# A change to a kernel

A Trainium2 kernel in raw Bass. Each change is traced through the code before it is run; then its result is given, and at the end why.

## The inputs

From the reference program:

~~~python
D_MODEL = 1024
BATCH = 1
SEQ = 1024
DEPTH = 1
N_META = 16
NORM_EPS = 1e-6
RWKV_HEADS = 16
RWKV_HEAD_DIM = 64
RWKV_WIDTH = RWKV_HEADS * RWKV_HEAD_DIM
DECAY_LORA = 64
AAA_LORA = 64
GATE_LORA = 128
RWKV_GN_EPS = 64e-5
RWKV_COLS = 3 * RWKV_WIDTH + DECAY_LORA + AAA_LORA + GATE_LORA
DIFF_HEADS = 8
DIFF_HEAD_DIM = 64
DIFF_V_DIM = 2 * DIFF_HEAD_DIM
DIFF_QK_WIDTH = DIFF_HEADS * 2 * DIFF_HEAD_DIM
DIFF_V_WIDTH = DIFF_HEADS * DIFF_V_DIM
DIFF_COLS = 2 * DIFF_QK_WIDTH + DIFF_V_WIDTH
ROPE_THETA = 500000.0
ROPE_DIM = DIFF_HEAD_DIM // 4
Q_BLOCK = 128
GATE_COLS = 2 * D_MODEL
IN_COLS = RWKV_COLS + DIFF_COLS + GATE_COLS
N_GROUPS = 4
EXPERTS_PER_GROUP = 8
N_EXPERTS = N_GROUPS * EXPERTS_PER_GROUP
TOP_K = 2
EXPERT_FF = 512
MOE_BLOCK = 128
kernel_name = 'hybrid_rwkv7_diffattn_hmoe'
~~~

The reference program's inputs, by name, type and shape:

~~~text
x: float32 [1, 1024, 1024]
meta_tokens: float32 [16, 1024]
norm1_w: float32 [1, 1024]
w_in: float32 [1, 1024, 8448]
rwkv_mu: float32 [1, 3328]
rwkv_w0: float32 [1, 1024]
rwkv_w2: float32 [1, 64, 1024]
rwkv_a0: float32 [1, 1024]
rwkv_a2: float32 [1, 64, 1024]
rwkv_g2: float32 [1, 128, 1024]
rwkv_k_k: float32 [1, 1024]
rwkv_k_a: float32 [1, 1024]
rwkv_r_k: float32 [1, 16, 64]
rwkv_ln_w: float32 [1, 1024]
rwkv_ln_b: float32 [1, 1024]
q_norm_w: float32 [1, 64]
k_norm_w: float32 [1, 64]
lambda_q1: float32 [1, 64]
lambda_k1: float32 [1, 64]
lambda_q2: float32 [1, 64]
lambda_k2: float32 [1, 64]
diff_subln_w: float32 [1, 128]
w_branch_rwkv: float32 [1, 1024, 1024]
w_branch_diff: float32 [1, 1024, 1024]
w_out: float32 [1, 1024, 1024]
norm2_w: float32 [1, 1024]
router_group_w: float32 [1, 1024, 4]
router_group_b: float32 [1, 4]
router_expert_w: float32 [1, 1024, 32]
router_expert_b: float32 [1, 32]
expert_w_gate: float32 [1, 32, 1024, 512]
expert_w_up: float32 [1, 32, 1024, 512]
expert_w_down: float32 [1, 32, 512, 1024]
~~~

## The kernel

This version passes the check below. Parts that the changes do not touch are left out, as marked.

~~~python
import math
from contextlib import ExitStack
import numpy as np
import concourse.bass as bass
from concourse import mybir
F32 = mybir.dt.float32
F32R = mybir.dt.float32r
I32 = mybir.dt.int32
BF16 = mybir.dt.bfloat16
U32 = mybir.dt.uint32
ALU = mybir.AluOpType
ACT = mybir.ActivationFunctionType
AX = mybir.AxisListType
META, SEQ, D = 16, 1024, 1024
T = META + SEQ
TT = 104
NT = T // TT
KD = D // 128
# ... lines 19 to 21 left out
RWKV_COLS = 3 * D + LW + LA + LG
RT = RWKV_COLS // 128
GT = 2 * D // 128
DH, DD = 8, 64
DIFF_COL = RWKV_COLS
GATE_COL = RWKV_COLS + 3 * D
ROPE, THETA = DD // 4, 500000.0
OPEN = 16
# ... lines 30 to 34 left out
    def __init__(self, eng, sem, start=0):
        self.eng, self.sem, self.n = eng, sem, start
    def __call__(self, ins):
        self.n += 1
        ins.then_inc(self.sem, 1)
        self.eng.wait_ge(self.sem, self.n + OPEN)
def scope(nc, st):
    def sb(name, shape, dt=F32):
        return st.enter_context(nc.sbuf_tensor(name, shape, dt))
    def ps(name, shape):
        return st.enter_context(nc.psum_tensor(name, shape, F32))
    sems = []
    def sem(name, first=OPEN):
# ... lines 48 to 56 stand in the diff
    return sb, ps, sem, begin
def constants(nc, c):
    with ExitStack() as st:
        sb, ps, sem, begin = scope(nc, st)
        zeroed = sem("ident_zeroed")
        block = begin()
        @block.gpsimd
        def _(pool):
            nc.gpsimd.memset(c.eps[:], EPS).then_inc(zeroed, 1)
            nc.gpsimd.memset(c.ident[:], 0.0).then_inc(zeroed, 1)
            pool.wait_ge(zeroed, 2 + OPEN)
            nc.gpsimd.affine_select(out=c.ident[:], in_=c.ident[:], compare_op=ALU.not_equal, fill=1.0,
                                    base=0, pattern=[[-1, 128]], channel_multiplier=1).then_inc(zeroed, 1)
            pool.wait_ge(zeroed, 3 + OPEN)
def norm1(nc, c):
    with ExitStack() as st:
        sb, ps, sem, begin = scope(nc, st)
        h = sb("n1_h", [TT, NT, D])
        sq = sb("n1_sq", [TT, D])
# ... lines 76 to 78 left out
        w = sb("n1_w", [TT, D])
        pt = ps("n1_pt", [128, 4, 2, 512])
        w_in = sem("n1_w_in")
        h_in = [sem(f"n1_h_in{t}") for t in range(NT)]
# ... lines 83 to 85 left out
        block = begin()
        here = lambda t: slice(t * TT, (t + 1) * TT)
        @block.gpsimd
        def _(pool):
            for x in (c.uH, c.uL):
                nc.gpsimd.memset(x[:, :, T:TP].bitcast(F32), 0.0).then_inc(padded, 1)
            pool.wait_ge(padded, 2 + OPEN)
# ... lines 93 to 95 left out
        def _(sp):
            sp.dma_start(h[0:META, 0, :], c.meta_tokens).then_inc(h_in[0], 16)
            sp.dma_start(h[META:TT, 0, :], c.x[0, 0:TT - META, :]).then_inc(h_in[0], 16)
            sp.dma_start(w[:], c.norm1_w.to_broadcast([TT, D])).then_inc(w_in, 16)
            for t in range(1, NT):
                sp.dma_start(h[:, t, :], c.x[0, t * TT - META:(t + 1) * TT - META, :]).then_inc(h_in[t], 16)
        @block.scalar
        def _(act):
            def spread(t):
                act.wait_ge(h_in[t], (32 if t == 0 else 16) + OPEN)
                nc.scalar.activation(sq[:], h[:, t, :], ACT.Square, accum_out=ms[:, t:t + 1]).then_inc(sq_done, 1)
                act.wait_ge(sq_done, t + 1 + OPEN)
                nc.scalar.activation(rs[:, t:t + 1], ms[:, t:t + 1], ACT.Sqrt, bias=c.eps[0:TT, :], scale=1.0 / D).then_inc(rs_done, 1)
            spread(0)
            spread(1)
            for t in range(NT):
                if t + 2 < NT:
                    spread(t + 2)
                act.wait_ge(t_done, t + 1 + OPEN)
                nc.scalar.copy(wide(c.uH, t), turned(t)).then_inc(high, 1)
        @block.vector
        def _(dve):
            def normed(t):
                dve.wait_ge(rs_done, t + 1 + OPEN)
                nc.vector.reciprocal(ri[:, t:t + 1], rs[:, t:t + 1]).then_inc(ri_done, 1)
                dve.wait_ge(ri_done, t + 1 + OPEN)
                nc.vector.scalar_tensor_tensor(out=h[:, t, :], in0=h[:, t, :], scalar=ri[:, t:t + 1], in1=w[:],
                                               op0=ALU.mult, op1=ALU.mult).then_inc(u_done, 1)
            dve.wait_ge(w_in, 16 + OPEN)
            normed(0)
            normed(1)
            for t in range(NT):
                if t + 2 < NT:
                    normed(t + 2)
                dve.wait_ge(high, t + 1 + OPEN)
                nc.vector.tensor_tensor(wide(c.uL, t), turned(t), wide(c.uH, t), ALU.subtract).then_inc(low, 1)
            dve.wait_ge(low, NT + OPEN)
        @block.tensor
        def _(pe):
            for t in range(NT):
                pe.wait_ge(u_done, t + 1 + OPEN)
                if t >= 4:
                    pe.wait_ge(low, t - 3 + OPEN)
                for k in range(KD):
                    last = nc.tensor.transpose(pt[:, t % 4, k // 4, (k % 4) * TT:(k % 4 + 1) * TT],
                                               h[:, t, k::KD], c.ident[0:TT, 0:TT])
                last.then_inc(t_done, 1)
# ... lines 143 to 147 left out
def project_recurrent(nc, c):
    with ExitStack() as st:
        sb, ps, sem, begin = scope(nc, st)
# ... lines 151 to 183 left out
        zero = sb("pf_zero", [SLOTS, D])
# ... lines 185 to 192 left out
        zeroed, cleared, head_in = sem("pf_zeroed"), sem("pf_cleared"), sem("pf_head_in")
# ... lines 194 to 202 left out
        block = begin()
        half = lambda h: slice(64 * h, 64 * h + 64)
# ... lines 205 to 223 left out
        def _(pool):
            tt = nc.gpsimd.tensor_tensor
            nc.gpsimd.memset(zero[:], 0.0).then_inc(zeroed, 1)
            for p in range(NF):
                pool.wait_ge(prep_act, ac(p, "Pi"))
                pool.wait_ge(prep_dve, dv(p, "kp"))
                tt(kh[:], kp[:], Pi[:], ALU.mult).then_inc(prep_pool, 1)
                pool.wait_ge(prep_dve, dv(p, "kk"))
                pool.wait_ge(wide_read["wa"], 6 * p + 6 + OPEN)
                if p > 0:
                    pool.wait_ge(stored[BHAT], 16 * p + OPEN)
                tt(b_[:], kk[:], a[:, p % 2, :], ALU.mult).then_inc(prep_pool, 1)
                pool.wait_ge(prep_pool, po(p, "b"))
                tt(b_[:], b_[:], Pi[:], ALU.mult).then_inc(prep_pool, 1)
        @block.sync
        def _(sp):
# ... lines 240 to 264 left out
            for j, src in enumerate((mu[:, 0:D], mu[:, D:2 * D], mu[:, 2 * D:3 * D], c.rwkv_w0, c.rwkv_a0,
# ... lines 266 to 268 left out
            sp.dma_start(rows_[NF * NP:NF * NP + 2, :], row(mu[:, 3 * D:RWKV_COLS])).then_inc(consts, 16)
            load_lora(0)
            load_lora(1)
            for n in range(2, NTILE + 1):
                if n == 8:
                    sp.wait_ge(zeroed, 1 + OPEN)
                    for x in range(NE, NBLK):
                        sp.dma_start(c.yD[x * SLOTS:(x + 1) * SLOTS, :], zero[:]).then_inc(cleared, 16)
# ... lines 277 to 290 left out
            sp.wait_ge(cleared, 16 * OVER + OPEN)
# ... lines 292 to 295 left out
        def _(pe):
            def wide_piece(kind, p, j):
# ... lines 298 to 314 left out
                elif kind == "wa":
# ... lines 316 to 324 left out
                    for h in range(2):
                        last = mm(wide[:, h, 0:hi - lo_], wa[half(h), p % 2, :], lo[half(h), 0, lo_:hi], start=True, stop=True)
# ... lines 327 to 337 left out
            def multiply(n):
# ... lines 339 to 343 left out
                for k in range(KD):
                    for j, (ww, uu) in enumerate(((wH, c.uH), (wH, c.uL), (wL, c.uH))):
# ... lines 346 to 367 left out
        def _(act):
# ... lines 369 to 377 left out
            def decay_and_rate(p):
                for j, (lo_, hi) in enumerate(PIECES):
# ... lines 380 to 407 left out
            def gate(p):
                for j, (lo_, hi) in enumerate(PIECES):
# ... lines 410 to 422 left out
            for n in range(NTILE):
# ... lines 424 to 438 left out
                elif j == 1:
                    roots(p, (2,))
                    gate(p)
# ... lines 442 to 444 left out
        def _(dve):
# ... lines 446 to 510 left out
            for h in range(2):
                nc.vector.memset(ones[half(h), half(h)], 1.0).then_inc(made, 1)
# ... lines 513 to 549 left out
def project_heads(nc, c):
    NB = 2 * D // 512
    G = 512 // DD
    with ExitStack() as st:
        sb, ps, sem, begin = scope(nc, st)
# ... lines 555 to 589 left out
        block = begin()
        w_v = c.w_in.rearrange("o (p k) f -> p (o k) f", k=KD)
        U = 2 * NT
# ... lines 593 to 595 left out
        def _(sp):
            for j, src in enumerate((c.q_norm_w, c.k_norm_w)):
                sp.dma_start(nw[:, j, :], src.to_broadcast([TT, DD])).then_inc(tables, 16)
            sp.dma_start(cos[:], c.rope_cos).then_inc(tables, 16)
            sp.dma_start(sin[:], c.rope_sin).then_inc(tables, 16)
            with sp.Fori(0, NB + 1) as i:
                sp.wait_ge(low, KD * i + KD + OPEN)
                sp.dma_start(w[:], w_v[:, :, bass.ds(i * 512 + DIFF_COL + 512, 512)]).then_inc(w_ready, 16)
        def multiply(pe, b, t, slot, blk=None):
            for k in range(KD):
                if blk is not None:
                    pe.wait_ge(low, KD * blk + k + 1 + OPEN)
                for j, (uu, ww) in enumerate(((c.uH, wH), (c.uH, wL), (c.uL, wH))):
# ... lines 609 to 619 left out
        def _(pe):
            def turn(i, u):
                pe.wait_ge(roped, U * i + u + 1 + OPEN)
                pe.wait_ge(staged, U * i + u - 1 + OPEN) if u >= 2 else pe.wait_ge(staged, U * i + OPEN)
                for k in range(4):
                    last = nc.tensor.transpose(tp[:, u % 2, k * TT:(k + 1) * TT],
                                               qn[:, u % 2, k * 128:(k + 1) * 128], c.ident[0:TT, 0:TT])
                last.then_inc(turned, 1)
            with pe.Fori(0, NI) as i:
                for u in range(U):
                    b, t = divmod(u, NT)
                    pe.wait_ge(normed, U * i + u - 1 + OPEN) if u >= 2 else pe.wait_ge(normed, U * i + OPEN)
                    multiply(pe, b, t, u % 2, 2 * i + b if t == 0 else None)
                    if u >= 1:
                        turn(i, u - 1)
                turn(i, U - 1)
            pe.wait_ge(normed, QK + OPEN)
            for u in range(U):
                b, t = divmod(u, NT)
                if u >= 2:
                    pe.wait_ge(v_copied, u - 1 + OPEN)
                multiply(pe, b, t, u % 2, 2 * NI + b if t == 0 else None)
        @block.scalar
        def _(act):
            def stage(i, u):
# ... lines 645 to 650 left out
                if t == NT - 1:
                    act.wait_ge(staged, U * i + u + 1 + OPEN)
                    act.dma_start(c.qkT[bass.ds(8 * i + 4 * b, 4)].rearrange("k p t -> p k t"),
# ... lines 654 to 656 left out
            with act.Fori(0, NI) as i:
# ... lines 658 to 685 left out
        def _(dve):
# ... lines 687 to 691 left out
            for part in range(2):
                with dve.Fori(part * (NI // 2), (part + 1) * (NI // 2)) as i:
# ... lines 694 to 716 left out
        def _(pool):
            pool.wait_ge(tables, 64 + OPEN)
            with pool.Fori(0, NI) as i:
                ch = Chain(pool, rope_step, 3 * U * i)
                for u in range(U):
                    b, t = divmod(u, NT)
                    pool.wait_ge(normed, U * i + u + 1 + OPEN)
                    q3 = qn[:, u % 2, :].rearrange("p (g d) -> p g d", g=G)
                    h = ROPE // 2
                    cs = cos[:, t, :].unsqueeze(1).to_broadcast([TT, G, ROPE])
                    sn = sin[:, t, :].unsqueeze(1).to_broadcast([TT, G, ROPE])
                    ch(nc.gpsimd.tensor_tensor(ra[:], q3[:, :, 0:ROPE], cs, ALU.mult))
                    ch(nc.gpsimd.tensor_tensor(rb[:, :, 0:h], q3[:, :, h:ROPE], sn[:, :, 0:h], ALU.mult))
                    ch(nc.gpsimd.tensor_tensor(rb[:, :, h:ROPE], q3[:, :, 0:h], sn[:, :, h:ROPE], ALU.mult))
                    nc.gpsimd.tensor_tensor(q3[:, :, 0:ROPE], ra[:], rb[:], ALU.add).then_inc(roped, 1)
                    pool.wait_ge(roped, U * i + u + 1 + OPEN)
def attention(nc, c):
    with ExitStack() as st:
        sb, ps, sem, begin = scope(nc, st)
# ... lines 736 to 780 left out
        block = begin()
        NU = DH * NS
        NG2 = 2 * GT
# ... lines 784 to 800 left out
        def _(sp):
            def load_w(g):
                if g >= 2:
                    sp.wait_ge(gw_low, g - 1 + OPEN)
                sp.dma_start(w[:, g % 2], c.w_in.rearrange("o (p k) f -> p (o k) f", k=KD)[:, :, GATE_COL + g * 128:GATE_COL + (g + 1) * 128]).then_inc(gw_in[g % 2], 16)
# ... lines 806 to 817 left out
            def store_gate(x):
                sp.wait_ge(g_copied, x + 1 + OPEN)
                sp.dma_start(c.pT[RT + x // 2, :, META + x % 2 * 512:META + (x % 2 + 1) * 512], gev[:, x % 2, :]).then_inc(g_stored[x % 2], 16)
            load_w(0)
            load(0)
            load_w(1)
            for j, src in enumerate((c.lambda_q1, c.lambda_k1, c.lambda_q2, c.lambda_k2)):
                sp.dma_start(lams[:, j, :], src.to_broadcast([TS, DD])).then_inc(tables, 16)
            load(1)
# ... lines 827 to 836 stand in the diff
                sp.wait_ge(stored[s], 16 * NU // 2 + OPEN)
                sp.wait_ge(g_stored[s], 16 * GT + OPEN)
        @block.gpsimd
        def _(pool):
            nc.gpsimd.memset(maskf[:], 0.0).then_inc(mask_made, 1)
            pool.wait_ge(mask_made, 1 + OPEN)
            nc.gpsimd.affine_select(out=maskf[:], in_=maskf[:], compare_op=ALU.is_ge, fill=-3.0e38,
                                    base=0, pattern=[[-1, TS]], channel_multiplier=1).then_inc(mask_made, 1)
        @block.tensor
        def _(pe):
            filled = [0]
            def fill(n):
                for m in range(filled[0], min(filled[0] + n, NG2 * FIRST)):
                    x, step = divmod(m, FIRST)
                    kk, j = divmod(step, 3)
                    g, half = divmod(x, 2)
                    if step == 0:
                        pe.wait_ge(g_copied, x + OPEN)
                        if half == 0:
                            pe.wait_ge(gw_low, g + 1 + OPEN)
                    ww, uu = ((wH, c.uH), (wH, c.uL), (wL, c.uH))[j]
                    last = nc.tensor.matmul(bank[:, GATE:GATE + 512], ww[:, g % 2, kk, :],
                                            uu[:, kk, META + half * 512:META + (half + 1) * 512],
# ... lines 860 to 863 left out
            def score(u, n, p):
                lo, hi = p
                s, t = u // NS % 2, u % NS
                half = slice(64 * n, 64 * n + 64)
                at = place(u, n)
                return nc.tensor.matmul(bank[:, at + lo:at + hi], q[half, s, META + t * TS:META + (t + 1) * TS],
                                        k[half, s, lo:hi], start=True, stop=hi <= keys(u) - TS)
            def masked(u, n):
                first, at = keys(u) - TS, place(u, n)
                for lo, hi in pieces(u, n):
                    if hi > first:
                        cut = max(lo, first)
                        last = nc.tensor.matmul(bank[:, at + cut:at + hi], identb[:], mask[:, cut - first:hi - first],
# ... lines 877 to 891 left out
            def turn(u, g):
                if g == 0:
                    pe.wait_ge(mixed, u + 1 + OPEN)
                for x, j in enumerate(groups(u)[g]):
# ... lines 896 to 898 left out
            def times(u, g):
# ... lines 900 to 903 left out
                for x, j in enumerate(groups(u)[g]):
# ... lines 905 to 930 left out
        def _(dve):
# ... lines 932 to 976 left out
            for u in range(NU + 1):
# ... lines 978 to 986 left out
                if u % 4 == 2 and u // 4 + 2 < GT:
                    gate_split(u // 4 + 2)
        @block.scalar
        def _(act):
# ... lines 991 to 1016 left out
            for u in range(NU + 1):
# ... lines 1018 to 1025 left out
                if u % 4 == 2 and u // 4 + 2 < GT:
# ... lines 1027 to 1029 left out
def rwkv(nc, c):
    with ExitStack() as st:
        sb, ps, sem, begin = scope(nc, st)
# ... lines 1033 to 1074 left out
        block = begin()
        mm, tr = nc.tensor.matmul, nc.tensor.transpose
        half = lambda h: slice(64 * h, 64 * h + 64)
# ... lines 1078 to 1085 left out
        GN_MID = {"sum0": "dve", "sum1": "dve", "mean": "dve", "sub": "pool", "sq": "pool", "var0": "dve", "var1": "dve",
                  "std": "act", "rin": "dve", "nrm": "pool", "t0": "pe", "e0": "act", "t1": "pe", "e1": "act", "t2": "pe",
                  "e2": "act", "add": "pool", "gate": "pool"}
        GN_END = dict(GN_MID, sub="dve", sq="act", nrm="dve", add="dve", gate="dve")
# ... lines 1090 to 1094 left out
        def round_(r):
# ... lines 1096 to 1101 left out
            for k, n in enumerate((2, 6, 7, 8, 9, 10, 11, 12, 13)):
# ... lines 1103 to 1115 left out
        SPREAD = {"sum0": 0, "sum1": 1, "mean": 1, "sub": 1, "sq": 1, "var0": 6, "var1": 7, "std": 8, "rin": 9, "nrm": 9,
                  "t0": 13, "e0": 13, "t1": 14, "e1": 14, "t2": 15, "e2": 15, "add": 15, "gate": 15}
# ... lines 1118 to 1138 left out
        def _(sp):
# ... lines 1140 to 1145 left out
            def load_rest(p):
                z = p % 2
                if p >= 2:
                    sp.wait_ge(*gn_at(p - 2, "gate"))
                for dst, j in ((bon, BONUS), (g, GATED)):
                    sp.dma_start(dst[:, z], c.rwD[p, j]).then_inc(e_in[z], 16)
            def store(p):
                sp.wait_ge(*gn_at(p, "gate"))
# ... lines 1154 to 1168 left out
        def _(pe):
            def masked(ch):
# ... lines 1171 to 1175 left out
                for j in range(2):
                    for h in range(2):
                        last = mm(bank[0:TT, h, 2 * j * TT:(2 * j + 2) * TT].rearrange("p (a t) -> p a t", a=2),
                                  bk[half(h), z, j, cols], kr[half(h), z, :, cols], start=True, stop=True)
                last.then_inc(m_done, 1)
            def solve(ch, n):
# ... lines 1182 to 1185 left out
                if n == 2:
                    if ch >= 2:
                        pe.wait_ge(*at_dve(ch - 2, 13))
                    for h in range(2):
                        last = mm(bank[0:TT, bx + h, 0:TT], kr[half(h), z, 0, cols], bk[half(h), z, 0, cols], start=True, stop=True)
# ... lines 1191 to 1244 left out
            def seq(ch, q):
                p, z, cols = place(ch)
                t, m, s = ch % NT, ch % MS, ch % TS4
                vv = lambda h: tok[:, s, 2, half(h)]
# ... lines 1249 to 1259 left out
                elif q == 2:
                    pe.wait_ge(seq_act, 4 * ch + 1 + OPEN)
                    for h in range(2):
                        last = mm(o(1, h), Qf[:, s, h, :], R[:, half(h)], start=True, stop=True)
                elif q == 3:
                    pe.wait_ge(*at_dve(ch, 13))
                    pe.wait_ge(seq_act, 4 * ch + 2 + OPEN)
                    for h in range(2):
                        last = mm(o(0, h), Gf[:, s, h, :], R2[:, half(h)], start=True, stop=True)
# ... lines 1269 to 1274 left out
                else:
                    if t < NT - 1:
                        pe.wait_ge(seq_add, added(ch))
                    for h in range(2):
                        mm(o(2, h), M4[:, m, h, 1, :], Uu[:, half(h)], start=(t == 0 or h == 0), stop=False, skip_group_check=t > 0)
# ... lines 1280 to 1377 left out
        def _(pool):
            def solve(ch, n):
                ln = ch % 2
                eye = c.ident[0:TT, 0:TT].unsqueeze(1).to_broadcast([TT, 2, TT])
                if n == 6:
                    pool.wait_ge(m_read, ch + 1 + OPEN)
                    if ch >= 2:
                        pool.wait_ge(*at_dve(ch - 2, 9))
                    nc.gpsimd.tensor_tensor(Q[:, ln, 0], M4[:, ch % MS, :, 0, :], eye, ALU.add).then_inc(spool[ln], 1)
            def norm(p, name):
                if who(p)[name] == "pool":
                    norm_wide(nc.gpsimd, p, name).then_inc(gn["pool"], 1)
            walk({"solve": solve, "gn": norm})
        @block.vector
        def _(dve):
# ... lines 1393 to 1465 left out
            for h in range(2):
                nc.vector.memset(ones[half(h), half(h)], 1.0).then_inc(made, 1)
# ... lines 1468 to 1472 left out
NE = NG * EG
FF = 512
SLOTS = 128
OVER = 2 * SEQ // (SLOTS + 1)
NBLK = NE + OVER
BIG = 1.0e30
TS = 128
NS = SEQ // TS
def three(nc, out, aH, aL, bH, bL, first, last):
    nc.tensor.matmul(out, aH, bH, start=first, stop=False)
    nc.tensor.matmul(out, aL, bH, start=False, stop=False)
    return nc.tensor.matmul(out, aH, bL, start=False, stop=last)
def merge_branches(nc, c):
    with ExitStack() as st:
        sb, ps, sem, begin = scope(nc, st)
# ... lines 1488 to 1490 left out
        stage = sb("mb_stage", [128, 2, D])
# ... lines 1492 to 1502 left out
        y_in = [sem(f"mb_y_in{k}") for k in range(KD)]
# ... lines 1504 to 1509 left out
        w_high, w_low = sem("mb_w_high"), sem("mb_w_low")
        o_squared, ms_done, rs_done, ri_done = (sem("mb_" + n) for n in ("o_squared", "ms_done", "rs_done", "ri_done"))
        o_normed, o_turned, o_high, o_low = (sem("mb_o_" + n) for n in ("normed", "turned", "high", "low"))
        product, opened, gated, summed = sem("mb_product"), sem("mb_opened"), sem("mb_gated"), sem("mb_summed")
        block = begin()
# ... lines 1515 to 1517 left out
        def _(sp):
            def load_w(q):
                src = (c.w_branch_rwkv, c.w_branch_diff)[q // KD]
                if q >= 2:
                    sp.wait_ge(w_low, q - 1 + OPEN)
                i = q % KD
                sp.dma_start(w[:, q % 2], src.rearrange("o (k p) f -> p (o k) f", p=128)[:, :, i * 128:(i + 1) * 128]).then_inc(w_in[q % 2], 16)
# ... lines 1525 to 1537 left out
            load_w(0)
            for k in range(KD):
                sp.dma_start(c.mT[:, k, :], c.yrT[k, :, META:]).then_inc(y_in[k], 16)
            load_w(1)
# ... lines 1542 to 1546 left out
            for q in range(NU):
# ... lines 1548 to 1552 left out
                if q + 2 < NU:
                    load_w(q + 2)
                    load_g(q + 2)
        @block.tensor
        def _(pe):
            def unit(q):
                aH, aL = (yH, yL) if q < KD else (oH, oL)
                pe.wait_ge(w_low, q + 1 + OPEN)
# ... lines 1561 to 1590 left out
        def _(act):
# ... lines 1592 to 1616 left out
            for k in range(KD):
                act.wait_ge(y_in[k], 16 + OPEN)
# ... lines 1619 to 1639 left out
        def _(dve):
            tt = nc.vector.tensor_tensor
            def w_split(q):
                dve.wait_ge(w_high, q + 1 + OPEN)
                tt(wL[:, q % 2], w[:, q % 2], wH[:, q % 2], ALU.subtract).then_inc(w_low, 1)
# ... lines 1645 to 1664 left out
            def gate(q):
# ... lines 1666 to 1673 left out
                else:
                    if q > KD:
                        dve.wait_ge(summed, i + OPEN)
                    tt(split(part[:]), src, g, ALU.mult).then_inc(gated, 1)
                    dve.wait_ge(gated, q + 1 + OPEN)
                    tt(c.mT[:, i, :], c.mT[:, i, :], part[:], ALU.add).then_inc(summed, 1)
# ... lines 1680 to 1690 left out
            for q in range(NU):
# ... lines 1692 to 1697 left out
                gate(q)
# ... lines 1699 to 1702 left out
def output_and_route(nc, c):
    NR = NG + NE
    with ExitStack() as st:
        sb, ps, sem, begin = scope(nc, st)
# ... lines 1707 to 1710 left out
        n2 = sb("or_n2", [TS, D])
        h = sb("or_h", [TS, 2, D])
        sq = sb("or_sq", [TS, D])
# ... lines 1714 to 1716 left out
        u = sb("or_u", [TS, 2, D])
# ... lines 1718 to 1720 left out
        h_in = [sem(f"or_h_in{s}") for s in range(2)]
# ... lines 1722 to 1734 left out
        block = begin()
        @block.sync
        def _(sp):
            for s in range(2):
                sp.dma_start(h[:, s, :], c.x[0, s * TS:(s + 1) * TS, :]).then_inc(h_in[s], 16)
            sp.dma_start(n2[:], c.norm2_w.to_broadcast([TS, D])).then_inc(w_in, 16)
            sp.dma_start(wr[:, :, 0:NG], c.router_group_w.rearrange("o (k p) e -> p (o k) e", p=128)).then_inc(w_in, 16)
            sp.dma_start(wr[:, :, NG:NR], c.router_expert_w.rearrange("o (k p) e -> p (o k) e", p=128)).then_inc(w_in, 16)
            for t in range(NS):
                s, m = t % 2, t // 2
                if t >= 2:
                    sp.wait_ge(normed, t - 1 + OPEN)
                    sp.wait_ge(h_out[s], 16 * m + OPEN)
                    sp.dma_start(h[:, s, :], c.x[0, t * TS:(t + 1) * TS, :]).then_inc(h_in[s], 16)
                sp.wait_ge(added, t + 1 + OPEN)
                sp.dma_start(c.h2D[t], h[:, s, :]).then_inc(h_out[s], 16)
                sp.wait_ge(normed, t + 1 + OPEN)
                sp.dma_start(c.u2D[t * TS:(t + 1) * TS, :], u[:, s, :]).then_inc(u_out[s], 16)
            for s in range(2):
                sp.wait_ge(h_out[s], 16 * NS // 2 + OPEN)
                sp.wait_ge(u_out[s], 16 * NS // 2 + OPEN)
# ... lines 1756 to 1794 left out
        def _(dve):
# ... lines 1796 to 1802 left out
            for t in range(NS):
                s = t % 2
                dve.wait_ge(product, t + 1 + OPEN)
                dve.wait_ge(h_in[s], 16 * (t // 2 + 1) + OPEN)
# ... lines 1807 to 1818 left out
        def _(act):
# ... lines 1820 to 1832 left out
            for t in range(NS):
# ... lines 1834 to 1839 left out
                nc.scalar.activation(rs[:, s:s + 1], ms[:, s:s + 1], ACT.Sqrt, bias=c.eps[:],
                                     scale=1.0 / D).then_inc(rs_done, 1)
# ... lines 1842 to 1848 left out
def dispatch(nc, c):
    with ExitStack() as st:
        sb, ps, sem, begin = scope(nc, st)
# ... lines 1852 to 1863 left out
        ob = sb("di_ob", [128, OVER, NE])
        obi = sb("di_obi", [128, 1, OVER])
        of = sb("di_of", [128, 2, OVER])
# ... lines 1867 to 1881 left out
        cleared = sem("di_cleared", 0)
        scattered = [sem(f"di_scattered{j}", 0) for j in range(2)]
        block = begin()
        @block.sync
        def _(sp):
            sp.dma_start(bias[:, 0:NG], c.router_group_b.to_broadcast([TS, NG])).then_inc(b_in, 16)
            sp.dma_start(bias[:, NG:], c.router_expert_b.to_broadcast([TS, NE])).then_inc(b_in, 16)
            for s in range(2):
                for dst, src in zip((c.wgu[:, s, 0], c.wgu[:, s, 1], c.wd[:, s]), expert_weights(c, s)):
                    sp.dma_start(dst, src).then_inc(first_in, 16)
            sp.wait_ge(first_in, 96 + OPEN)
        @block.gpsimd
        def _(pool):
# ... lines 1895 to 1898 left out
            nc.gpsimd.iota(obi[:], pattern=[[0, 1], [1, OVER]], base=0, channel_multiplier=0,
# ... lines 1900 to 1911 left out
            for t in range(NS):
                for j in range(2):
                    if t >= 1:
                        pool.wait_ge(scattered[j], 16 * t)
                    pool.indirect_dma_start(c.slotD, bass.IndirectOffsetOnAxis(ap=c.sidx[:, j, t:t + 1], axis=0),
# ... lines 1917 to 1920 left out
        def _(act):
            act.wait_ge(shifted, 1 + OPEN)
            nc.scalar.activation(ge[:], ge[:], ACT.Exp).then_inc(g_exp, 1)
            act.wait_ge(shifted, 2 + OPEN)
            nc.scalar.activation(sm[:, E2, :], sm[:, DF, :], ACT.Exp).then_inc(e2_exp, 1)
        @block.tensor
        def _(pe):
            pe.wait_ge(o_ready, 1 + OPEN)
            pe.wait_ge(made, 9 + OPEN)
            flat = lambda x: x.rearrange("p t e -> p (t e)")
            nc.tensor.matmul(pR[:, 0:NS * NE], lt[:], flat(O[:]), start=True, stop=False)
            nc.tensor.matmul(pR[:, 0:NS * NE], ones[:, 0:TS], flat(pre[:]), start=False, stop=True)
            nc.tensor.matmul(pC[:, 0:NE], ones[:], O[:, NS - 1, :], start=True, stop=False)
            nc.tensor.matmul(pC[:, 0:NE], ones[:], pre[:, NS - 1, :], start=False, stop=True).then_inc(ranked, 1)
        @block.vector
        def _(dve):
# ... lines 1937 to 1944 left out
            def first_max(vals, n, m, idx, oh, over):
                ch(red(r(m), vals, AX.X, ALU.max))
                ch(tt(oh, vals, over(r(m)), ALU.is_lt))
                ch(nc.vector.scalar_tensor_tensor(out=oh, in0=oh, scalar=1000.0, in1=iot(n), op0=ALU.mult, op1=ALU.add))
                ch(red(r(idx), oh, AX.X, ALU.min))
                ch(tt(oh, iot(n), over(r(idx)), ALU.is_equal))
# ... lines 1951 to 1965 left out
            dve.sem_inc(o_ready, 1)
# ... lines 1967 to 1971 left out
            ch(nc.vector.reciprocal(c.gate[:, 0, :], r(DEN)))
            ch(tt(c.gate[:, 1, :], c.gate[:, 0, :], r(E2), ALU.mult))
# ... lines 1974 to 1990 left out
            for j, oh in enumerate((oh1, oh2)):
                ch(tt(t2[:], slot[:], oh[:], ALU.mult))
                ch(red(sf[:, j, :], t2[:], AX.X, ALU.add))
                nc.vector.tensor_copy(c.sidx[:, j, :], sf[:, j, :]).then_inc(slots_done, 1)
            ch(tt(ob[:], nov[:, INC, :].unsqueeze(1).to_broadcast([128, OVER, NE]),
                  obi[:, 0, :].unsqueeze(2).to_broadcast([128, OVER, NE]), ALU.is_le))
# ... lines 1997 to 1999 left out
            ch(nc.vector.tensor_copy(c.over[:], of[0:1, :, :]))
def expert_weights(c, e):
    return [w.rearrange("o e (p k) f -> (o e) p k f", k=k)[bass.ds(e, 1)].rearrange("o p k f -> (o p) k f")
            for w, k in ((c.expert_w_gate, KD), (c.expert_w_up, KD), (c.expert_w_down, FF // 128))]
def experts(nc, c):
    with ExitStack() as st:
        sb, ps, sem, begin = scope(nc, st)
        wgu, wd = c.wgu, c.wd
        idx = sb("ex_idx", [SLOTS, 2], U32)
        x = sb("ex_x", [SLOTS, 2, D])
        xTH = sb("ex_xTH", [128, 2, KD, SLOTS], F32R)
        xTL = sb("ex_xTL", [128, 2, KD, SLOTS], F32R)
        sg = sb("ex_sg", [SLOTS, FF])
        hid = sb("ex_hid", [SLOTS, FF])
        hTH = sb("ex_hTH", [128, FF // 128, SLOTS], F32R)
        hTL = sb("ex_hTL", [128, FF // 128, SLOTS], F32R)
        y = sb("ex_y", [SLOTS, 2, D])
        wH = sb("ex_wH", [128, 2, KD * FF], F32R)
        wL = sb("ex_wL", [128, 2, KD * FF], F32R)
        bank = ps("ex_bank", [128, 8, 512])
        idx_in = [sem(f"ex_idx_in{s}", 0) for s in range(2)]
# ... lines 2021 to 2027 stand in the diff
        y_moved = sem("ex_y_moved")
        y_out = [sem(f"ex_y_out{s}") for s in range(2)]
        block = begin()
        FK = FF // 128
        HALF = KD * FF // 2
        GATE_BANK = (2, 7)
        UP_BANK = 3
        G, U, DN = range(3)
        rank = lambda j, n: 3 * n + (-1, 1, 3)[j]
        ORANK = 3 * NE
        def raw(j, s):
            return (wgu[:, s, j].rearrange("p k f -> p (k f)") if j < 2 else wd[:, s].rearrange("p k f -> p (k f)"))
        def load(sp, j, s, e):
            dst = wgu[:, s, j] if j < 2 else wd[:, s]
            sp.dma_start(dst, expert_weights(c, e)[j]).then_inc(w_in[j][s], 16)
        @block.sync
        def _(sp):
            def reload(j, s, n, r):
                sp.wait_ge(w_low, 2 * r + 2 + OPEN)
                load(sp, j, s, n + 2)
            reload(G, 0, 0, 0)
            with sp.Fori(0, NE // 2 - 2) as i:
                for s in range(2):
                    n = 2 * i + s
                    reload(U, s, n, rank(U, n))
                    reload(G, 1 - s, n + 1, rank(G, n + 1))
                    reload(DN, s, n, rank(DN, n))
            n = NE - 4
            reload(U, 0, n, rank(U, n))
            reload(G, 1, n + 1, rank(G, n + 1))
# ... lines 2058 to 2073 stand in the diff
                pool.dma_start(idx[:, s:s + 1], c.slotD[bass.ds(n * SLOTS, SLOTS), :].bitcast(U32)).then_inc(idx_in[s], 16)
                pool.wait_ge(idx_in[s], 16 * times + 16)
                pool.sem_inc(asked, 1)
                pool.indirect_dma_start(x[:, s, :], None, c.u2D, bass.IndirectOffsetOnAxis(ap=idx[:, s:s + 1], axis=0)).then_inc(gathered[s], 16)
            with pool.Fori(0, NE // 2) as i:
                for s in range(2):
# ... lines 2080 to 2090 stand in the diff
            return nc.tensor.matmul(out, aH, bL, start=False, stop=last)
        def turn_x(pe, s, n, times):
            pe.wait_ge(gathered[s], 16 * times + 16)
            pe.wait_ge(x_low, n + OPEN)
            for k in range(KD):
                last = nc.tensor.transpose(bank[:, k // 4, (k % 4) * 128:(k % 4 + 1) * 128], x[:, s, k::KD], c.ident[:])
            last.then_inc(x_turned, 1)
        def into_hidden(pe, out, s, r, w):
            for h in range(2):
                pe.wait_ge(w_low, 2 * r + h + 1 + OPEN)
# ... lines 2101 to 2104 left out
        def gate(pe, s, n, r, w):
# ... lines 2106 to 2116 left out
        def project(pe, n, r, w):
            pe.wait_ge(h_low, n + 1 + OPEN)
            pe.wait_ge(y_moved, n + OPEN)
            for h in range(2):
                pe.wait_ge(w_low, 2 * r + h + 1 + OPEN)
                for k in range(2 * h, 2 * h + 2):
                    for o in range(2):
                        cols = slice(k * D + o * 512, k * D + (o + 1) * 512)
# ... lines 2125 to 2128 left out
        def _(pe):
            turn_x(pe, 0, 0, 0)
            turn_x(pe, 1, 1, 0)
            gate(pe, 0, 0, 0, 0)
            up(pe, 0, 0, rank(U, 0), 1)
            with pe.Fori(0, NE // 2 - 1) as i:
                for s in range(2):
                    n = 2 * i + s
                    gate(pe, 1 - s, n + 1, rank(G, n + 1), s)
                    turn_h(pe, n)
                    turn_x(pe, s, n + 2, i + 1)
                    project(pe, n, rank(DN, n), 1 - s)
                    up(pe, 1 - s, n + 1, rank(U, n + 1), s)
            n = NE - 2
            gate(pe, 1, n + 1, rank(G, n + 1), 0)
            turn_h(pe, n)
            project(pe, n, rank(DN, n), 1)
            up(pe, 1, n + 1, rank(U, n + 1), 0)
# ... lines 2147 to 2154 stand in the diff
                    gate(pe, 0, n + NE, r, 0)
# ... lines 2156 to 2161 stand in the diff
                act.wait_ge(w_in[j][s], 16 * times + OPEN)
                act.wait_ge(w_used, free + OPEN)
                part = slice(h * HALF, (h + 1) * HALF)
                nc.scalar.copy(wH[:, w, part], raw(j, s)[:, part]).then_inc(w_high, 1)
            def split(j, s, h, r, w, times):
                high(j, s, h, r, w, times, 2 * (r - 2) + h + 1)
            def move_x(s, n):
                act.wait_ge(x_turned, n + 1 + OPEN)
                nc.scalar.copy(xTH[:, s].rearrange("p (b k) t -> p b (k t)", b=2), bank[:, 0:2, :]).then_inc(x_high, 1)
            def open_gate(s, n, r):
# ... lines 2172 to 2177 left out
            def move_y(s, n, times, r):
# ... lines 2179 to 2182 left out
                act.dma_start(c.yD[bass.ds(n * SLOTS, SLOTS), :], y[:, s, :]).then_inc(y_out[s], 16)
# ... lines 2184 to 2194 left out
            with act.Fori(0, NE // 2 - 1) as i:
# ... lines 2196 to 2205 left out
                    for h in range(2):
                        split(DN, 1 - s, h, rank(DN, n + 1), s, i + s)
            n, i = NE - 2, NE // 2 - 1
            split(U, 1, 0, rank(U, n + 1), 0, i)
            move_h(n)
            split(U, 1, 1, rank(U, n + 1), 0, i)
            open_gate(1, n + 1, rank(G, n + 1))
            move_y(0, n, i, rank(DN, n))
            for h in range(2):
                split(DN, 1, h, ORANK - 1, 1, i)
# ... lines 2216 to 2223 stand in the diff
                    for h in range(2):
                        high(G, 0, h, r, 0, n + NE // 2, 2 * r)
                    for h in range(2):
                        high(U, 0, h, r + 1, 1, n + NE // 2, 2 * r)
                    for h in range(2):
                        high(DN, 0, h, r + 2, 0, n + NE // 2, 2 * r + 2)
                    open_gate(0, n + NE, r)
                    move_h(n + NE)
# ... lines 2232 to 2237 stand in the diff
        def _(dve):
            def low(j, s, h, r, w):
                dve.wait_ge(w_high, 2 * r + h + 1 + OPEN)
                part = slice(h * HALF, (h + 1) * HALF)
                nc.vector.tensor_tensor(wL[:, w, part], raw(j, s)[:, part], wH[:, w, part], ALU.subtract).then_inc(w_low, 1)
            def low_x(s, n):
                dve.wait_ge(x_high, n + 1 + OPEN)
                flat = lambda t: t[:, s].rearrange("p (b k) t -> p b (k t)", b=2)
                nc.vector.tensor_tensor(flat(xTL), bank[:, 0:2, :], flat(xTH), ALU.subtract).then_inc(x_low, 1)
            def low_h(n):
# ... lines 2248 to 2268 left out
            with dve.Fori(0, NE // 2 - 1) as i:
# ... lines 2270 to 2276 left out
                        low(G, s, h, rank(G, n + 2), 1 - s)
                    low(DN, 1 - s, 0, rank(DN, n + 1), s)
                    mix(1 - s, n + 1, rank(U, n + 1))
                    low(DN, 1 - s, 1, rank(DN, n + 1), s)
            n = NE - 2
            low_h(n)
            for h in range(2):
                low(U, 1, h, rank(U, n + 1), 0)
            low(DN, 1, 0, ORANK - 1, 1)
            mix(1, n + 1, rank(U, n + 1))
# ... lines 2287 to 2294 stand in the diff
                    for j in range(3):
                        for h in range(2):
# ... lines 2297 to 2346 stand in the diff
    c.meta_tokens = ins["meta_tokens"]
    c.norm1_w = ins["norm1_w"]
    c.w_in = ins["w_in"]
    c.rwkv_mu = ins["rwkv_mu"]
    c.rwkv_w0 = ins["rwkv_w0"]
    c.rwkv_w2 = ins["rwkv_w2"]
    c.rwkv_a0 = ins["rwkv_a0"]
    c.rwkv_a2 = ins["rwkv_a2"]
    c.rwkv_g2 = ins["rwkv_g2"]
# ... lines 2356 to 2385 left out
    c.vD = dram("s_v", [NT, TT, D])
    c.yrT = dram("s_yrT", [KD, 128, T])
    c.h2D = dram("s_h2", [NS, TS, D])
    c.u2D = dram("s_u2", [SEQ, D])
    c.slotD = dram("s_slot", [NBLK * SLOTS, 1], I32)
    c.yD = dram("s_y", [NBLK * SLOTS, D])
    c.oD = dram("s_o", [NS, TS, D])
    c.pT = dram("s_pT", [RT + GT, 128, T])
    c.rwD = dram("s_rw", [NF, 7, 128, T])
    with ExitStack() as st:
        sb = lambda name, shape, dt=F32: st.enter_context(nc.sbuf_tensor(name, shape, dt))
# ... lines 2397 to 2399 left out
        c.gate = sb("gate", [TS, 2, NS])
        c.sidx = sb("sidx", [TS, 2, NS], U32)
        c.over = sb("over", [1, 2, OVER], I32)
# ... lines 2403 to 2405 left out
        with ExitStack() as st2:
# ... lines 2407 to 2413 left out
            if upto >= 3 and not skip_at:
                attention(nc, c)
        if upto >= 4:
            rwkv(nc, c)
        if upto >= 5:
            with ExitStack() as st2:
                c.mT = st2.enter_context(nc.sbuf_tensor("mT", [128, KD, SEQ], F32))
                c.wideH = st2.enter_context(nc.sbuf_tensor("wideH", [128, KD, SEQ], F32R))
                c.wideL = st2.enter_context(nc.sbuf_tensor("wideL", [128, KD, SEQ], F32R))
                merge_branches(nc, c)
                if upto >= 6:
                    output_and_route(nc, c)
            with ExitStack() as st2:
                c.wgu = st2.enter_context(nc.sbuf_tensor("wgu", [128, 2, 2, KD, FF], F32))
                c.wd = st2.enter_context(nc.sbuf_tensor("wd", [128, 2, FF // 128, D], F32))
                if upto >= 7:
# ... lines 2430 to 2437 stand in the diff
    ang = np.arange(T, dtype=np.float32)[:, None] * freq[None, :].astype(np.float32)
    cos, sin = np.cos(ang), np.sin(ang)
    tiles = lambda a: np.ascontiguousarray(a.reshape(NT, TT, ROPE).transpose(1, 0, 2).astype(np.float32))
    return tiles(np.concatenate([cos, cos], 1)), tiles(np.concatenate([-sin, sin], 1))
def chunk_masks():
    p, f = np.arange(TT)[:, None], np.arange(TT)[None, :]
    same = p // SUB == f // SUB
    mask4 = np.stack([-1.0 * (same & (p < f)), 1.0 * (p <= f), 1.0 * (p < f), 1.0 * (p <= f)], 1)
    maskn = np.stack([-1.0 * (same & (p > f)), -1.0 * (~same & (p > f))], 1)
    return mask4.astype(np.float32), maskn.astype(np.float32)
_CONST = dict(zip(("rope_cos", "rope_sin", "mask4", "maskn"), rope_tables() + chunk_masks()))
def kernel(**inputs):
# ... lines 2450 to 2461 left out
    out = nc.dram_tensor("out_0", [1, SEQ, D], F32, kind="ExternalOutput").ap()
# ... lines 2463 to 2465 left out
~~~

## The check

Each version is built for the chip and then run in the instruction-level simulator with its race detector on. The run must end, and the outputs must be finite and agree with the reference within bounds. A version can fail by a data race, a semaphore race, a deadlock, NaN or inf, wrong values, a read of memory that it has not written, or a refusal by the build. The simulator fills memory that was never written with NaN and refuses most reads of bytes that still belong to an earlier tile.

## Change 1, to the kernel above

~~~diff
--- before.py
+++ after.py
@@ -48,9 +48,10 @@
         sems.append((nc.alloc_semaphore(name), first))
         return sems[-1][0]
     def begin():
-        for x, first in sems:
+        engines = (nc.gpsimd, nc.sync, nc.scalar, nc.vector, nc.tensor)
+        for n, (x, first) in enumerate(sems):
             if first:
-                nc.gpsimd.sem_inc(x, first)
+                engines[n % 5].sem_inc(x, first)
         nc.all_engine_barrier()
         return st.enter_context(nc.Block())
     st.callback(lambda: nc.clear_and_free_semaphores([x for x, _ in sems]))
@@ -827,10 +828,10 @@
             for u in range(NU + 1):
                 if u % 2 == 0 and u // 2 < NG2:
                     store_gate(u // 2)
+                if u % 4 == 0 and u // 4 + 2 < GT:
+                    load_w(u // 4 + 2)
                 if u >= 1:
                     store(u - 1)
-                if u % 4 == 2 and u // 4 + 2 < GT:
-                    load_w(u // 4 + 2)
                 if u % NS == 1 and 1 < u // NS + 1 < DH:
                     load(u // NS + 1)
             for s in range(2):
@@ -2021,7 +2022,7 @@
         gathered = [sem(f"ex_gathered{s}", 0) for s in range(2)]
         w_in = [[sem(f"ex_w{j}_in{s}") for s in range(2)] for j in "gud"]
         w_high, w_low, w_used = sem("ex_w_high"), sem("ex_w_low"), sem("ex_w_used")
-        asked, over_stored = sem("ex_asked"), sem("ex_over_stored")
+        asked, over_stored, rows_in = sem("ex_asked"), sem("ex_over_stored"), sem("ex_rows_in")
         x_turned, x_high, x_low = sem("ex_x_turned"), sem("ex_x_high"), sem("ex_x_low")
         opened, silu, mixed = sem("ex_opened"), sem("ex_silu"), sem("ex_mixed")
         h_turned, h_high, h_low = sem("ex_h_turned"), sem("ex_h_high"), sem("ex_h_low")
@@ -2058,16 +2059,24 @@
             reload(DN, 0, n, rank(DN, n))
             reload(U, 1, n + 1, rank(U, n + 1))
             reload(DN, 1, n + 1, rank(DN, n + 1))
+            sp.wait_ge(w_low, 2 * rank(U, NE - 1) + 2 + OPEN)
+            sp.dma_start(wgu[:, 1].rearrange("p a k f -> p (a k f)").rearrange("p (n d) -> p n d", d=D),
+                         c.h2D.rearrange("n p d -> p n d")).then_inc(rows_in, 16)
+            sp.wait_ge(rows_in, 16 + OPEN)
             expert = sp.alloc_register("ex_sp_expert")
             used = sp.alloc_register("ex_sp_used")
-            with sp.Fori(0, OVER) as n:
-                sp.reg_load(used, c.over[0:1, 1, bass.ds(n, 1)])
+            def overflow(n):
+                if n == OVER:
+                    return
+                sp.reg_load(used, c.over[0:1, 1, n:n + 1])
                 with sp.If_ne(used, 0):
-                    sp.reg_load(expert, c.over[0:1, 0, bass.ds(n, 1)])
+                    sp.reg_load(expert, c.over[0:1, 0, n:n + 1])
                     sp.wait_ge(w_low, 2 * (ORANK + 3 * n) + OPEN)
                     e = sp.snap(expert, min_val=0, max_val=NE - 1)
                     for j in range(3):
                         load(sp, j, 0, e)
+                    overflow(n + 1)
+            overflow(0)
         @block.gpsimd
         def _(pool):
             def gather(s, n, times):
@@ -2080,11 +2089,15 @@
                     pool.wait_ge(x_turned, 2 * i + OPEN)
                     gather(s, 2 * i + s, i)
             used = pool.alloc_register("ex_pool_used")
-            with pool.Fori(0, OVER) as n:
-                pool.reg_load(used, c.over[0:1, 1, bass.ds(n, 1)])
+            def overflow(n):
+                if n == OVER:
+                    return
+                pool.reg_load(used, c.over[0:1, 1, n:n + 1])
                 with pool.If_ne(used, 0):
                     pool.wait_ge(x_turned, n + NE + OPEN)
                     gather(0, n + NE, n + NE // 2)
+                    overflow(n + 1)
+            overflow(0)
         def three(out, aH, aL, bH, bL, first, last):
             nc.tensor.matmul(out, aH, bH, start=first, stop=False)
             nc.tensor.matmul(out, aL, bH, start=False, stop=False)
@@ -2147,8 +2160,10 @@
             turn_h(pe, n + 1)
             project(pe, n + 1, ORANK - 1, 1)
             used = pe.alloc_register("ex_pe_used")
-            with pe.Fori(0, OVER) as n:
-                pe.reg_load(used, c.over[0:1, 1, bass.ds(n, 1)])
+            def overflow(n):
+                if n == OVER:
+                    return
+                pe.reg_load(used, c.over[0:1, 1, n:n + 1])
                 with pe.If_ne(used, 0):
                     r = ORANK + 3 * n
                     turn_x(pe, 0, n + NE, n + NE // 2)
@@ -2156,6 +2171,8 @@
                     up(pe, 0, n + NE, r + 1, 1)
                     turn_h(pe, n + NE)
                     project(pe, n + NE, r + 2, 0)
+                    overflow(n + 1)
+            overflow(0)
         @block.scalar
         def _(act):
             def high(j, s, h, r, w, times, free):
@@ -2216,8 +2233,10 @@
             move_h(n + 1)
             move_y(1, n + 1, i, ORANK - 1)
             used = act.alloc_register("ex_act_used")
-            with act.Fori(0, OVER) as n:
-                act.reg_load(used, c.over[0:1, 1, bass.ds(n, 1)])
+            def overflow(n):
+                if n == OVER:
+                    return
+                act.reg_load(used, c.over[0:1, 1, n:n + 1])
                 with act.If_ne(used, 0):
                     r = ORANK + 3 * n
                     move_x(0, n + NE)
@@ -2232,6 +2251,8 @@
                     move_y(0, n + NE, n + NE // 2, r + 2)
                     act.wait_ge(y_out[0], 16 * (n + NE // 2 + 1) + OPEN)
                     act.sem_inc(over_stored, 1)
+                    overflow(n + 1)
+            overflow(0)
             for s in range(2):
                 act.wait_ge(y_out[s], 16 * NE // 2 + OPEN)
         @block.vector
@@ -2287,8 +2308,10 @@
             low(DN, 1, 1, ORANK - 1, 1)
             low_h(n + 1)
             used = dve.alloc_register("ex_dve_used")
-            with dve.Fori(0, OVER) as n:
-                dve.reg_load(used, c.over[0:1, 1, bass.ds(n, 1)])
+            def overflow(n):
+                if n == OVER:
+                    return
+                dve.reg_load(used, c.over[0:1, 1, n:n + 1])
                 with dve.If_ne(used, 0):
                     r = ORANK + 3 * n
                     low_x(0, n + NE)
@@ -2297,50 +2320,39 @@
                             low(j, 0, h, r + j, j % 2)
                     mix(0, n + NE, r + 1)
                     low_h(n + NE)
+                    overflow(n + 1)
+            overflow(0)
 def combine(nc, c):
     with ExitStack() as st:
         sb, ps, sem, begin = scope(nc, st)
-        h = sb("co_h", [TS, 2, D])
-        y = sb("co_y", [TS, 2, 2, D])
-        h_in = [sem(f"co_h_in{s}") for s in range(2)]
-        y_in = [[sem(f"co_y_in{s}{j}", 0) for j in range(2)] for s in range(2)]
+        h = c.wgu[:, 1].rearrange("p a k f -> p (a k f)").rearrange("p (n d) -> p n d", d=D)
+        y = sb("co_y", [TS, NS, 2, D])
+        y_in = [sem(f"co_y_in{t}", 0) for t in range(NS)]
         half = sem("co_half")
         summed = sem("co_summed")
-        out = [sem(f"co_out{s}") for s in range(2)]
+        out = sem("co_out")
         block = begin()
+        @block.gpsimd
+        def _(pool):
+            for t in range(NS):
+                for j in range(2):
+                    pool.indirect_dma_start(y[:, t, j, :], None, c.yD,
+                                            bass.IndirectOffsetOnAxis(ap=c.sidx[:, j, t:t + 1], axis=0)).then_inc(y_in[t], 16)
+        @block.vector
+        def _(dve):
+            for t in range(NS):
+                dve.wait_ge(y_in[t], 32)
+                nc.vector.scalar_tensor_tensor(out=h[:, t, :], in0=y[:, t, 0, :], scalar=c.gate[:, 0, t:t + 1], in1=h[:, t, :],
+                                               op0=ALU.mult, op1=ALU.add).then_inc(half, 1)
+                dve.wait_ge(half, t + 1 + OPEN)
+                nc.vector.scalar_tensor_tensor(out=h[:, t, :], in0=y[:, t, 1, :], scalar=c.gate[:, 1, t:t + 1], in1=h[:, t, :],
+                                               op0=ALU.mult, op1=ALU.add).then_inc(summed, 1)
         @block.sync
         def _(sp):
             for t in range(NS):
-                if t >= 2:
-                    sp.wait_ge(out[t % 2], 16 * (t // 2) + OPEN)
-                sp.dma_start(h[:, t % 2, :], c.h2D[t]).then_inc(h_in[t % 2], 16)
-        @block.gpsimd
-        def _(pool):
-            for t in range(NS):
-                if t >= 2:
-                    pool.wait_ge(summed, t - 1 + OPEN)
-                for j in range(2):
-                    pool.indirect_dma_start(y[:, t % 2, j, :], None, c.yD,
-                                            bass.IndirectOffsetOnAxis(ap=c.sidx[:, j, t:t + 1], axis=0)).then_inc(y_in[t % 2][j], 16)
-        @block.vector
-        def _(dve):
-            for t in range(NS):
-                s = t % 2
-                dve.wait_ge(h_in[s], 16 * (t // 2) + 16 + OPEN)
-                dve.wait_ge(y_in[s][0], 16 * (t // 2) + 16)
-                nc.vector.scalar_tensor_tensor(out=h[:, s, :], in0=y[:, s, 0, :], scalar=c.gate[:, 0, t:t + 1], in1=h[:, s, :],
-                                               op0=ALU.mult, op1=ALU.add).then_inc(half, 1)
-                dve.wait_ge(half, t + 1 + OPEN)
-                dve.wait_ge(y_in[s][1], 16 * (t // 2) + 16)
-                nc.vector.scalar_tensor_tensor(out=h[:, s, :], in0=y[:, s, 1, :], scalar=c.gate[:, 1, t:t + 1], in1=h[:, s, :],
-                                               op0=ALU.mult, op1=ALU.add).then_inc(summed, 1)
-        @block.scalar
-        def _(act):
-            for t in range(NS):
-                act.wait_ge(summed, t + 1 + OPEN)
-                act.dma_start(c.out[0, t * TS:(t + 1) * TS, :], h[:, t % 2, :]).then_inc(out[t % 2], 16)
-            for s in range(2):
-                act.wait_ge(out[s], 16 * NS // 2 + OPEN)
+                sp.wait_ge(summed, t + 1 + OPEN)
+                sp.dma_start(c.out[0, t * TS:(t + 1) * TS, :], h[:, t, :]).then_inc(out, 16)
+            sp.wait_ge(out, 16 * NS + OPEN)
 def build(nc, ins, out, cst, upto=99, skip_at=False):
     c = Shared()
     c.x = ins["x"]
@@ -2430,8 +2442,8 @@
                     dispatch(nc, c)
                 if upto >= 8:
                     experts(nc, c)
-            if upto >= 9:
-                combine(nc, c)
+                if upto >= 9:
+                    combine(nc, c)
 def rope_tables():
     half = ROPE // 2
     freq = np.exp(np.float32(-math.log(THETA)) * np.arange(half, dtype=np.float32) * np.float32(2.0) / np.float32(ROPE))
~~~

### Trace

1. The hunks, in order.
- `begin()`: the opening increments move from `nc.gpsimd` to `engines[n % 5]`, for the semaphores of every phase.
- `attention`, sync: `load_w(u // 4 + 2)` moves from `u % 4 == 2` to `u % 4 == 0`, ahead of `store(u - 1)`. It touches `w`, `gw_in`, `gw_low`.
- `experts`: new semaphore `rows_in`.
- `experts`, sync: a DMA of `c.h2D` into `wgu[:, 1]`, then a wait. The overflow loop becomes nested Ifs.
- `experts`, gpsimd, tensor, scalar, vector: the same nesting, with `n` a Python integer.
- `combine`: `h` aliases `wgu[:, 1]`, `y` becomes `[TS, NS, 2, D]`, one `y_in[t]` per tile, one `out`; output DMAs move from scalar to sync.
- `build`: `combine` moves inside the scope of `wgu` and `wd`.

2. `attention`. `load_w(g)` waits `gw_low >= g - 1 + OPEN`, so it waits for the split of block g-2, the last user of `w[:, g % 2]`.
- u=0: g=2 needs one split. u=4: g=3 needs two. u=8: g=4 needs three.
- The third split is vector's `gate_split(2)` at its u=2, fed by the load issued at sync u=0.
- Middle, u=32: g=10 needs nine splits; `gate_split(8)` is at vector u=26.
- Last, u=52: g=15 needs fourteen; `gate_split(13)` is at vector u=46. u=56 gives g=16, refused by `< GT`.

Could the earlier wait block the stores that vector needs? For g=4 and up, the needed split lies six units back. The first two splits are in left-out lines, presumably before the loop, since `load_w(0)` and `load_w(1)` precede it. No cycle is visible.

3. The new load into `wgu[:, 1]`. `rank(U, 31)` is 3*31+1 = 94, so the wait is 2*94+2+16 = 206. That covers ranks 0 to 94.
- G of expert 31 has rank 92 and U has rank 94; these are the last contents of `wgu[:, 1]`.
- Each `low` waits `w_high`, so scalar's copy from the same bytes is also finished. Only DN, rank 95, remains, and it reads `wd`.
- The DMA that filled this slot was waited for through `w_in` in `high`.
- Overflow loads name slot 0: `load(sp, j, 0, e)`. They never touch slot 1.

Sizes: 2*8*512 = 8192 floats per partition, against NS*D = 8*1024 = 8192. `c.h2D` was written in `output_and_route`, which waits for all its `h_out`. The load is ordered and matches in shape.

4. The nesting. OVER = 2048 // 129 = 15. Flag n is read only if flags 0 to n-1 were nonzero.

Can flag 3 be set with flag 2 clear? Used blocks are numbered from the running total of `nov[:, INC, :]` against `obi`, so used blocks form a prefix; the exact line for the flag is left out. All five engines read the same `c.over` and take the same branch.

For n=0: `x_turned >= 32 + OPEN`, gather times 16, rank 96. For n=7: rank 117. For n=14: rank 138, `w_low` wait 2*138+16 = 292. These equal the old register expressions. The sync wait `2 * (ORANK + 3n)` requires all earlier ranks, so slot 0 is free. `sp.snap(expert, ...)` now occurs at fifteen places instead of one; how registers for such values are released inside nested Ifs is not stated. That is a small build risk.

5. `combine`, space. `y` is 8*2*1024*4 = 65536 bytes. `wgu` is 65536 and `wd` 32768, together 163840 bytes per partition, beside small persistent tensors. `experts` already holds `wgu`, `wd` and about 104 KiB more. It fits.

6. `combine`, order. `y_in[t]` starts at 0 and gets 16 from each of two gathers; the wait is for 32, the full total of both, so a mixture of partial completions cannot meet it.
- t=0: vector waits 32, writes `h[:, 0, :]`, waits `half >= 17`, writes again, increments `summed` to 17. Sync waits 17 and stores.
- t=3: 20 on both. t=7: 24 on both. `out` ends at 16*8+16 = 144, which equals the last wait.

No slot is reused, so the removed waits on `summed` and `out` had only reuse to protect. `h` was filled before `rows_in >= 32`, inside the block of `experts`. `yD` stores were waited for on `y_out` there. The sixteen gathers in flight name 2048 rows altogether; the Trainium skill warns of too many descriptors for the carveout on the Pool queue but gives no smaller count that would refuse these.

7. `begin()`. Each scope registers `st.callback(lambda: nc.clear_and_free_semaphores(...))` inside `scope`, before the tensors and the Block are entered. An ExitStack unwinds last in, first out: the Block closes first, then the tensors, then the clear is emitted. The next scope allocates, emits `sem_inc`, and only then `nc.all_engine_barrier()`.

So what stands between the clear of a semaphore number and its next opening increment? Between the callback and `engines[n % 5].sem_inc(x, first)` the printed text has no barrier. The barrier inside `begin` comes after the increments; any synchronisation at the Block's end comes before the clear.

8. Does the old form need it? The old opening increments were all on `nc.gpsimd`. If the clear is issued there, program order on that one sequencer put clear, then increment, then barrier. The engine of the clear is not printed, but the call names no engine, so at least four of the five engines cannot be in order with it unless the call contains its own barrier, which no printed line shows.

9. Which semaphores meet this? In `norm1`, allocation n=0 is `n1_w_in` (gpsimd), and `h_in[0]`, n=1, goes to sync, `h_in[1]` to scalar, `h_in[2]` to vector, `h_in[3]` to tensor. Each core has 256 semaphores, and the freed numbers are for reuse by later scopes, such as `project_recurrent` with its several dozen.

Take a number freed by `norm1` and reopened by sync. Sync may run `sem_inc(x, 16)` as soon as the previous block is over, while the clear is still pending. If the clear lands second, the 16 is lost, and a wait of `16 + OPEN` = 32 sees at most 16. The Trainium skill says each engine has its own instruction stream and they synchronise only through semaphores, so nothing orders the pair. Even where the timing is lucky, the clear and the increment are unordered, and the waits depend on both.

10. Could the later barrier close it? It makes waits come after both clear and increment, but does not fix their mutual order, and that order decides the value. It does not close.

11. Weighing. Steps 2 to 6 show the moved load, `wgu[:, 1]`, the nesting and the new `combine` ordered and sized, apart from the register question. Step 7 leaves an unordered clear and increment on reused semaphores, met as soon as a later phase reopens a reused number on an engine other than the clearing one. A race detector would be expected to name it before the possible consequence, a hang on a lost 16. The open point is whether the clearing call synchronises all engines itself. The forecast is a semaphore race.

Verdict before the run: it fails with a semaphore race (chance of passing: 42 in 100).

### Result

The version failed with a semaphore race.

~~~text
SemaphoreRace: SP (I-378) increments semaphore 101:pf_w_ready1 from 0 to 16 but is not ordered after Pool (I-376), which cleared it: on hardware the increment may land before that and be discarded.
~~~

## Trying a fix

Steps 7 to 9 found this fault. Pool's I-376 is the clear from `nc.clear_and_free_semaphores`, and SP's I-378 is `engines[n % 5].sem_inc(x, first)` on `101:pf_w_ready1`, `first` being 16. A barrier between them, in the shared `begin()`, mends every phase and keeps the increments spread.

~~~diff
--- before.py
+++ after.py
@@ -50,4 +50,5 @@
     def begin():
         engines = (nc.gpsimd, nc.sync, nc.scalar, nc.vector, nc.tensor)
+        nc.all_engine_barrier()
         for n, (x, first) in enumerate(sems):
             if first:
~~~

The clear precedes the new barrier on Pool, and every opening increment follows it on its own engine; the old barrier still puts all waits after the increments. The cost is one more barrier per phase, with no new memory or semaphore of the scope. The first race may have hidden one in the nested overflow blocks, the load into `wgu[:, 1]` or the new `combine`, though steps 3 to 6 found each ordered. Passing is likely. Chance of passing: 85 in 100.

The patched version passed the check.

The run confirms that a barrier ahead of the opening increments cures the reported race, and that no second fault showed behind it; the patched version was not run on a chip. The increments stay spread and no part of the change is lost. Each phase gives up the chance for an engine to open its semaphores before the others arrive. A barrier after the clear inside `st.callback` would be another place.

## Why change 1 failed

The rule that decides the case is that an opening increment must be ordered after the clear of the same semaphore number, and a barrier after both does not order the two. It comes from the message. Before the change every opening increment was `nc.gpsimd.sem_inc`, on the engine that clears, so Pool's program order protected it. A chip could be harmed: a discarded 16 leaves a wait such as `16 + OPEN` unmet (not run).

The trace in hindsight. The forecast was right. Steps 7 and 8 decided it, and both hold. Step 8 left the clearing engine open ("if the clear is issued there"); the message names it. Step 11's open point is settled: the clearing call does not itself order the other engines after its clear. The register doubt of step 4 closes, because the patched version keeps the nested Ifs and passes. Step 6's doubt about descriptors is closed for the simulator only. Step 2 presumed the first two splits and step 4 the prefix of used blocks, both on left-out lines; the patched version keeps both. The recounts 206, 292, 144 and 163840 hold.

To carry over. When semaphore increments move from the engine that clears the semaphores to other engines, check that each increment is ordered after the clear, for instance by a barrier between them; a barrier after both orders only the later waits.
